# A change to a kernel

A Trainium2 kernel in raw Bass. Each change is traced through the code before it is run; then its result is given, and at the end why.

## The inputs

From the reference program:

~~~python
D_MODEL = 1024
BATCH = 1
SEQ = 512
DEPTH = 1
DEC_BATCH = 1
DEC_SEQ = 64
PAST_LEN = 512
CHUNK = 64
SSM_WIDTH = D_MODEL
SSM_GROUP = 16
SSM_GROUPS = SSM_WIDTH // SSM_GROUP
SSM_STATE = 64
N_HEADS = 16
HEAD_DIM = 64
N_KV_HEADS = 4
Q_PER_KV = N_HEADS // N_KV_HEADS
ATT_WIDTH = N_HEADS * HEAD_DIM
KV_WIDTH = N_KV_HEADS * HEAD_DIM
WINDOW = 128
WIN_CHUNKS = WINDOW // CHUNK
N_MEM = 256
X_HEADS = 4
X_HEAD_DIM = D_MODEL // X_HEADS
X_WIDTH = X_HEADS * X_HEAD_DIM
D_FF = 4 * D_MODEL
EPS = 1e-6
NEG_INF = -1e30
OFF_Q = SSM_WIDTH
OFF_K = OFF_Q + ATT_WIDTH
OFF_V = OFF_K + KV_WIDTH
OFF_GS = OFF_V + KV_WIDTH
OFF_GA = OFF_GS + D_MODEL
IN_WIDTH = OFF_GA + D_MODEL
kernel_name = "hybrid_s5_swa_streaming_step"
~~~

The reference program's inputs, by name, type and shape:

~~~text
x_prompt: float32 [1, 512, 1024]
x_sample: float32 [1, 64, 1024]
mem_prompt: float32 [1, 256, 1024]
cache_win_k: float32 [1, 1, 128, 4, 64]
cache_win_v: float32 [1, 1, 128, 4, 64]
state_ssm_re: float32 [1, 1, 64, 64]
state_ssm_im: float32 [1, 1, 64, 64]
cache_mem_k: float32 [1, 1, 256, 4, 256]
cache_mem_v: float32 [1, 1, 256, 4, 256]
norm_mix_pre: float32 [1, 1024]
norm_mix_post: float32 [1, 1024]
w_in: float32 [1, 1024, 4608]
ssm_a_re: float32 [1, 64, 64]
ssm_a_im: float32 [1, 64, 64]
ssm_log_dt: float32 [1, 64]
ssm_b_re: float32 [1, 64, 64, 16]
ssm_b_im: float32 [1, 64, 64, 16]
ssm_c_re: float32 [1, 64, 16, 64]
ssm_c_im: float32 [1, 64, 16, 64]
ssm_d: float32 [1, 1024]
w_glu: float32 [1, 1024, 1024]
attn_sinks: float32 [1, 16]
p_ssm: float32 [1, 1024, 1024]
p_att: float32 [1, 1024, 1024]
w_out: float32 [1, 1024, 1024]
norm_x_pre: float32 [1, 1024]
norm_x_post: float32 [1, 1024]
norm_mem: float32 [1, 1024]
w_xq: float32 [1, 1024, 1024]
w_xk: float32 [1, 1024, 1024]
w_xv: float32 [1, 1024, 1024]
w_xo: float32 [1, 1024, 1024]
norm_ff_pre: float32 [1, 1024]
norm_ff_post: float32 [1, 1024]
w_ff1: float32 [1, 1024, 4096]
w_ff2: float32 [1, 4096, 1024]
~~~

## The kernel

This version passes the check below. Parts that the changes do not touch are left out, as marked.

~~~python
import math
from contextlib import ExitStack
import concourse.bass as bass
from concourse import mybir
F32 = mybir.dt.float32
F32R = mybir.dt.float32r
I32 = mybir.dt.int32
ACT = mybir.ActivationFunctionType
ALU = mybir.AluOpType
AX = mybir.AxisListType
P = 128
D = 1024
KT = D // P
TP, TS = 512, 64
TT = TP + TS
HT = TT // 2
EPS = 1e-6
NMEM = 256
CH = 64
NKV, HD = 4, 64
KV = NKV * HD
PAIRS = 32
SB = 4
NB = TT // SB
# ... lines 25 to 31 left out
T_Z, T_PATT, T_GLU, T_PSSM, T_WOUT = 0, 36, 44, 52, 60
T_XK, T_XV, T_XQ, T_XO, T_FF = 68, 76, 84, 92, 100
QUARTERS = 4
T_END = T_FF + 16 * QUARTERS
AHEAD = 3
SSM_SLABS = {m: list(range(12 + 4 * m, 16 + 4 * m)) for m in range(-1, 5)}
SSM_SLABS[5], SSM_SLABS[6] = [32, 33], [34, 35]
G_MIX_PRE, G_MIX_POST, G_X_PRE, G_X_POST, G_MEM, G_FF_PRE, G_FF_POST, G_D = range(8)
# ... lines 40 to 43 left out
        self.eng, self.sem, self.base, self.k, self.i, self.per = eng, sem, 0, 0, None, 0
# ... lines 45 to 55 left out
def build(nc, a):
    ds = bass.ds
    ctx = ExitStack()
    with ctx:
        def at(off, name, shape, dt=F32):
            with ExitStack() as s:
                if off:
                    s.enter_context(nc.sbuf_tensor(f"below_{name}", [P, off // 4], F32))
                return s.enter_context(nc.sbuf_tensor(name, shape, dt))
# ... lines 65 to 67 left out
        N0 = W0 + 10 * KT * P * 4
        Z0 = N0 + 5 * TT * 4
        S0 = Z0 + 20 * TT * 4
        ident = at(0, "ident", [P, P])
        ones = at(512, "ones", [P, P])
        gains = at(1024, "gains", [P, 64])
        eps = at(1280, "eps", [P, 1])
# ... lines 75 to 84 left out
        rden = at(3712, "rden", [P, 2, 8])
        esink = at(3776, "esink", [P, 2, 8])
# ... lines 87 to 92 stand in the diff
        wraw = [at(W0 + s * 4096, f"wraw{s}", [P, KT, P]) for s in range(2)]
        wH = [at(W0 + (2 + s) * 4096, f"wH{s}", [P, KT, P], F32R) for s in range(4)]
# ... lines 95 to 101 stand in the diff
        xin = at(Q0, "xin", [P, 5, D])
        xn = at(Z0, "xn", [P, 2, D])
        xsq = [at(X0 + i * 4096, f"xsq{i}", [P, D]) for i in range(4)] + [at(N0, "xsq4", [P, D])]
# ... lines 105 to 144 left out
        bias = nxt("bias", [P, 8, 192])
# ... lines 146 to 151 left out
        ks = nxt("ks", [P, 2, 192])
# ... lines 153 to 157 left out
        cidi = at(S0, "cidi", [P, NB], I32)
        m1 = at(Q0, "m1", [P, KT, TT])
        bH = at(S0, "bH", [P, KT, TT], F32R)
        bL = at(S0 + KT * TT * 4, "bL", [P, KT, TT], F32R)
        gate = at(S0 + 36864, "gate", [P, 2, TT])
        gsig = at(S0 + 36864 + 2 * TT * 4, "gsig", [P, 2, TT])
# ... lines 164 to 170 stand in the diff
        mkT = at(S0 + 16384, "mkT", [P, KT, NMEM])
        smk = at(S0 + 24576, "smk", [P, 2, D])
        mvT = at(S0 + 32768, "mvT", [P, 2, NMEM])
        smkT = at(Q0, "smkT", [P, KT, NMEM])
        smv = at(Q0 + 8192, "smv", [P, 2, D])
        xq = at(Z0, "xq", [P, KT, TT])
        pc = [at(S0 + 32768 + b * 4096, f"pc{b}", [P, 4, NMEM]) for b in range(2)]
        ptc = at(S0 + 40960, "ptc", [P, 4, 2, P])
        yst = at(S0, "yst", [P, 5, D])
        gp = ctx.enter_context(nc.psum_tensor("gp", [P, 4, 512], F32))
        sp_ = ctx.enter_context(nc.psum_tensor("sp", [P, 4, 512], F32))
        x_copy = nc.dram_tensor("x_scratch", (P, KT * TT), F32).ap()
        gates = nc.dram_tensor("gates_scratch", (16, P, TT), F32).ap()
        def sem(name):
            return ctx.enter_context(nc.semaphore(name))
# ... lines 186 to 205 left out
        wl_done = sem("wl_done")
        gemm_done = sem("gemm_done")
        evac_act = sem("evac_act")
        evac_dve = sem("evac_dve")
        in_h = sem("in_h")
        in_l = sem("in_l")
        raw_ready = sem("raw_ready")
# ... lines 213 to 221 left out
        xt_cp = sem("xt_cp")
        g_ps = sem("g_ps")
# ... lines 224 to 230 stand in the diff
        disc_a = sem("disc_a")
        coef_ready = sem("coef_ready")
# ... lines 233 to 286 left out
        x_done = sem("x_done")
        yt_ps = sem("yt_ps")
        yt_cp = sem("yt_cp")
# ... lines 290 to 292 left out
        w_of = {n: a[n][0].rearrange("(k p) c -> p k c", p=P)
                for n in ("w_in", "p_att", "w_glu", "p_ssm", "w_out", "w_xk", "w_xv", "w_xq", "w_xo", "w_ff1")}
# ... lines 295 to 303 stand in the diff
            def load_w(t, s, src):
                if not isinstance(t, int) or t >= 2:
                    sp.wait_ge(wl_done, t - 1)
                sp.dma_start(wraw[s][:], src).then_inc(w_loaded[s], 16)
            for i, (t0, n) in enumerate(tok):
                src = a["x_prompt"][0, t0:t0 + n, :] if i < 4 else a["x_sample"][0]
                sp.dma_start(xin[0:n, i, :], src).then_inc(x_loaded[i], 16)
# ... lines 311 to 315 left out
            for i, name in enumerate(("ssm_a_re", "ssm_a_im", None, "state_ssm_re", "state_ssm_im")):
                if name:
                    src = a[name][0] if len(a[name].shape) == 3 else a[name][0, 0]
                    sp.dma_start(st5[:, i, :], src.rearrange("(r g) p -> r (g p)", g=2)).then_inc(st5_loaded, 16)
# ... lines 320 to 335 left out
            for t0, name in ((T_PATT, "p_att"), (T_GLU, "w_glu"), (T_PSSM, "p_ssm"), (T_WOUT, "w_out"), (T_XK, "w_xk"),
                             (T_XV, "w_xv"), (T_XQ, "w_xq"), (T_XO, "w_xo")):
                for j in range(8):
                    load_w(t0 + j, j % 2, w_of[name][:, :, j * P:(j + 1) * P])
                    if t0 == T_PATT and j >= 3:
                        load_gate = j - 3
                        if load_gate == 0:
                            for s in range(2):
                                sp.wait_ge(gate_stored[s], 16 * 8)
                            sp.wait_ge(att_done, 9)
                            sp.wait_ge(y_ps, 8)
                            sp.dma_start(x[:].rearrange("p k c -> p (k c)"), x_copy).then_inc(x_back, 16)
                        if load_gate >= 2:
                            sp.wait_ge(gsig_ready, load_gate - 1)
                        sp.dma_start(gate[:, load_gate % 2], gates[8 + load_gate]).then_inc(gate_loaded[load_gate % 2], 16)
                    if t0 == T_GLU and j < 7:
                        n = 5 + j
                        sp.wait_ge(gsig_ready, n - 1)
                        sp.dma_start(gate[:, n % 2], gates[8 + n if n < 8 else n - 8]).then_inc(gate_loaded[n % 2], 16)
                    if (t0 == T_PSSM and j >= 6) or (t0 == T_WOUT and j < 2):
# ... lines 356 to 366 stand in the diff
                        sp.wait_ge(gemm_done, T_XK)
                        sp.dma_start(smk[:], a["cache_mem_k"][0, 0].rearrange("(m p) h d -> p m (h d)", p=P)).then_inc(smk_loaded, 16)
                        sp.dma_start(smv[:], a["cache_mem_v"][0, 0].rearrange("(m p) h d -> p m (h d)", p=P)).then_inc(smv_loaded, 16)
            with sp.Fori(0, QUARTERS) as q:
                for j in range(8):
                    load_w(T_FF + 16 * q + j, j % 2, w_of["w_ff1"][:, :, ds(1024 * q + j * P, P)])
                for j in range(8):
                    load_w(T_FF + 8 + 16 * q + j, j % 2, w_ff2[:, ds(8 * q, 8), j * P:(j + 1) * P])
            for h in range(2):
                sp.wait_ge(yt_cp, 4 * (h + 1))
                c = slice(512 * h, 512 * (h + 1))
                sp.dma_start(a["y_prompt"][0].rearrange("(t p) c -> p t c", p=P)[:, :, c], yst[:, 0:4, c]).then_inc(stored, 16)
                sp.dma_start(a["y_sample"][0][:, c], yst[0:TS, 4, c]).then_inc(stored, 16)
            sp.wait_ge(stored, 16 * 6)
            sp.wait_ge(state_stored, 16 * 8)
            sp.wait_ge(mem_stored, 16 * 2)
        @block.gpsimd
        def _(pool):
# ... lines 385 to 479 left out
            def queries(n, b):
                if not isinstance(n, int) or n >= 2:
                        pool.wait_ge(s_ps, n - 1)
                for half in range(2):
                    for par in range(2):
                        src = z[64 * par:64 * par + 64, 8:16, ds(CH * n, CH)] \
                            .rearrange("p (s h j) q -> p h s j q", s=2, j=2)[:, half]
                        dst = qc[b][64 * half:64 * half + 64].rearrange("p (s h a) j q -> p h a s j q", s=2, h=2)[:, half, par]
                        last = g.tensor_copy(dst, src)
                        if (half, par) != (1, 1):
                            seq(last)
                last.then_inc(qc_ready, 1)
# ... lines 492 to 497 stand in the diff
            s_ = nc.scalar
            def split_h(t, j):
                w, s = j % 2, j % 4
                act.wait_ge(w_loaded[w], 8 * (t - w) + 16)
                if not isinstance(t, int) or t >= 4:
                    act.wait_ge(gemm_done, t - 3)
                s_.activation(wH[s][:], wraw[w][:], ACT.Copy).then_inc(wh_done, 1)
            def result(j):
                return gp[:, 2 * (j % 2):2 * (j % 2) + 2, 0:HT]
            def halves(ap):
                return ap.rearrange("p (h c) -> p h c", h=2)
# ... lines 509 to 517 left out
            def row_h(i):
                t0, n = tok[i]
# ... lines 520 to 523 left out
                last.then_inc(xh_done, 1) if i < 4 else last.then_inc(in_h, KT)
# ... lines 525 to 527 left out
            s_.activation(gains[:], sp_[:, 3, 0:64], ACT.Copy).then_inc(g_cp, 1)
            act.wait_ge(g_cp, 1)
            for i in range(5):
                row_h(i)
                if i < 3:
                    row_root(i + 2)
# ... lines 534 to 549 stand in the diff
                act.wait_ge(raw_ready, n_raw[0])
                s_.activation(dst, src, ACT.Copy).then_inc(in_h, 1)
            def evac_z(t, j):
                act.wait_ge(gemm_done, t + 1)
                dst = halves(z[:, t, :]) if isinstance(t, int) else halves(z[:, ds(t, 1), :].rearrange("p o c -> p (o c)"))
                s_.activation(dst, result(j), ACT.Copy).then_inc(evac_act, 1)
            for t in range(8):
                split_h(t + AHEAD, t + AHEAD)
                if t == 0:
                    act.wait_ge(st_ps, 1)
                    s_.activation(dz[:, 0:5, :], sp_[:, 3, 0:160].rearrange("p (i r) -> p i r", i=5), ACT.Copy).then_inc(st_cp, 1)
                if t == 1:
                    act.wait_ge(st_ps, 2)
                    for c in range(2):
                        for q in range(2):
                            src = sp_[0:64, 2 * c + q, :].rearrange("p (r g k) -> p g r k", g=2, k=16)
# ... lines 566 to 579 left out
                for i in {3: (0, 1), 4: (2, 3), 5: (4,)}.get(t, ()):
                    t0, n = tok[i]
                    for kh in range(2):
                        act.wait_ge(xt_ps, 2 * i + kh + 1)
                        src = sp_[:, (2 * i + kh) % 4, :].rearrange("p (k c) -> p k c", k=4)[:, :, 0:n]
# ... lines 585 to 591 left out
            def u_build(m, b):
# ... lines 593 to 595 left out
                for j in range(PB):
                    src = z[32 * j:32 * j + 32, ds(m, 1), :].rearrange("p o (c s) -> p (o s) c", s=SB)
# ... lines 598 to 628 left out
            with nc.allow_non_contiguous_dma(reason="16 sinks, once"):
                for j in range(2):
                    src = a["attn_sinks"][0].rearrange("(r j p) -> j r p", j=2, p=2)[j]
# ... lines 632 to 717 left out
            def mem_norm(i):
                act.wait_ge(mem_loaded[i], 16)
                if i == 1:
                    act.wait_ge(mm_ps, 1)
                seq(s_.activation(memn[:], memr[:], ACT.Square, accum_out=memss[:, i:i + 1]))
                s_.activation(memss[:, 2 + i:3 + i], memss[:, i:i + 1], ACT.Sqrt, bias=eps[:, 0:1], scale=1.0 / D) \
                  .then_inc(mn_ready, 1)
            def mem_cut(i):
                act.wait_ge(mm_ps, i + 1)
                for k in range(KT):
                    last = s_.activation(mmH[:, k, i * P:(i + 1) * P], sp_[:, 2 + k // 4, (k % 4) * P:(k % 4 + 1) * P],
                                         ACT.Copy, scale=gains[:, 8 * G_MEM + k:8 * G_MEM + k + 1])
                last.then_inc(mmh_done, 1)
            for j in range(8):
                t = T_WOUT + j
                split_h(t + AHEAD, j + AHEAD)
# ... lines 734 to 744 stand in the diff
                if t >= T_XV + 2:
                    act.wait_ge(kvt_ps, t - T_XK - 1)
                dst = mkT[:, j, :] if t < T_XV else mvT[:, j % 2, :]
                s_.activation(dst, gp[:, 2 * (j % 2), 0:NMEM], ACT.Copy).then_inc(evac_act, 1)
# ... lines 749 to 763 stand in the diff
                              sp_[:, 2 + i % 2, :].rearrange("p (k c) -> p k c", k=2), ACT.Copy).then_inc(smk_cp, 1)
            act.wait_ge(kvt_cp, 16)
# ... lines 766 to 775 stand in the diff
                if i >= 2:
                    act.wait_ge(xpt_ps, 2 * i - 2)
                for h in range(4):
                    last = s_.activation(pc[i % 2][0:n, h, :], gp[0:n, 2 * (i % 2) + h // 2, (h % 2) * NMEM:(h % 2 + 1) * NMEM],
                                         ACT.Exp, bias=negm[0:n, i % 2, h:h + 1], scale=1.0 / 16,
                                         accum_out=den[0:n, i % 2, h:h + 1])
                last.then_inc(xp_ready, 1)
            def cross_out(i):
                t0, n = tok[i]
# ... lines 785 to 787 left out
                s_.activation(ptc[:, 0:2, :, 0:n].rearrange("p h m q -> p (h m) q"),
                              sp_[:, 0, :].rearrange("p (i q) -> p i q", i=4)[:, :, 0:n], ACT.Copy).then_inc(xpt_cp, 1)
                act.wait_ge(xpt_ps, 2 * i + 2)
                s_.activation(ptc[:, 2:4, :, 0:n].rearrange("p h m q -> p (h m) q"),
                              sp_[:, 1, :].rearrange("p (i q) -> p i q", i=4)[:, :, 0:n], ACT.Copy).then_inc(xpt_cp, 1)
# ... lines 793 to 795 left out
                s_.activation(aH[:, :, t0:t0 + n].rearrange("p (b k) q -> p b k q", b=2),
                              sp_[:, 2:4, :].rearrange("p b (k q) -> p b k q", k=4)[:, :, :, 0:n], ACT.Copy).then_inc(ca_h, 1)
# ... lines 798 to 800 left out
                cross_out(i)
# ... lines 802 to 830 stand in the diff
            ff(QUARTERS - 1, True)
            root(5)
# ... lines 833 to 840 stand in the diff
            v = nc.vector
            def split_l(t, j):
                w, s = j % 2, j % 4
                dve.wait_ge(wh_done, t + 1)
                v.tensor_tensor(wL[s][:], wraw[w][:], wH[s][:], ALU.subtract).then_inc(wl_done, 1)
            def result(j):
                return gp[:, 2 * (j % 2):2 * (j % 2) + 2, 0:HT]
            def halves(ap):
                return ap.rearrange("p (h c) -> p h c", h=2)
            n_in = [0]
            def cut_l(dst, src, h):
                n_in[0] += 1
                dve.wait_ge(in_h, n_in[0])
                v.tensor_tensor(dst, src, h, ALU.subtract).then_inc(in_l, 1)
# ... lines 855 to 864 left out
            def row_l(i):
                t0, n = tok[i]
# ... lines 867 to 873 left out
                last.then_inc(xl_done, 1) if i < 4 else last.then_inc(in_l, KT)
# ... lines 875 to 881 left out
            n_in[0] = KT
            split_l(2, 2)
            dve.wait_ge(st5_loaded, 80)
            v.tensor_copy(st5[:, 2, :].rearrange("r (g p) -> r g p", g=2),
# ... lines 886 to 918 stand in the diff
                seq(v.tensor_tensor(out, x0, x1, op))
            for t in range(8):
                split_l(t + AHEAD, t + AHEAD)
# ... lines 922 to 1139 left out
            for j in range(8):
# ... lines 1141 to 1144 left out
                dve.wait_ge(evac_dve, 8 + j + 1)
                dve.wait_ge(in_l, n_in[0])
                v.tensor_tensor(raw[:, j % 2], sq[:, j % 2], m1[:, j, :], ALU.add).then_inc(raw_ready, 1)
                cut_l(bL[:, j, :], raw[:, j % 2], bH[:, j, :])
            def mem_scale(i):
                dve.wait_ge(mn_ready, i + 1)
                seq(v.reciprocal(memss[:, 4 + i:5 + i], memss[:, 2 + i:3 + i]))
                v.tensor_scalar(memn[:], memr[:], memss[:, 4 + i:5 + i], None, ALU.mult).then_inc(memr_used, 1)
            def mem_cut(i):
                dve.wait_ge(mmh_done, i + 1)
                for k in range(KT):
                    c = slice(i * P, (i + 1) * P)
                    last = v.scalar_tensor_tensor(mmL[:, k, c], sp_[:, 2 + k // 4, (k % 4) * P:(k % 4 + 1) * P],
                                                  gains[:, 8 * G_MEM + k:8 * G_MEM + k + 1], mmH[:, k, c],
                                                  ALU.mult, ALU.subtract)
# ... lines 1160 to 1169 stand in the diff
                v.tensor_copy(dst[:, :, (i % 8) * P:(i % 8 + 1) * P],
                              sp_[:, 2 + i % 2, 0:2 * P].rearrange("p (m c) -> p m c", m=2)).then_inc(kvt_cp, 1)
            split_l(T_XK + 3, 3)
            def beside_post(k):
# ... lines 1174 to 1190 stand in the diff
                if i:
                    dve.wait_ge(xm_ready, i)
                if i >= 2:
                    dve.wait_ge(xp_ready, i - 1)
                ps = gp[0:n, 2 * (i % 2):2 * (i % 2) + 2, :].rearrange("p b (h c) -> p b h c", h=2)
# ... lines 1196 to 1207 left out
            for i in range(5):
# ... lines 1209 to 1212 left out
                t0, n = tok[i]
                dve.wait_ge(ca_h, i + 1)
                c = slice(t0, t0 + n)
                v.tensor_tensor(aL[:, :, c].rearrange("p (b k) q -> p b k q", b=2),
                                sp_[:, 2:4, :].rearrange("p b (k q) -> p b k q", k=4)[:, :, :, 0:n],
                                aH[:, :, c].rearrange("p (b k) q -> p b k q", b=2), ALU.subtract).then_inc(ca_l, 1)
            for j in range(8):
                split_l(T_XO + j + AHEAD, j + AHEAD)
# ... lines 1221 to 1238 stand in the diff
                        split_l(t + AHEAD, j + AHEAD)
                    dve.wait_ge(gemm_done, t + 1)
                    v.tensor_tensor(halves(o[:, j, :]), halves(o[:, j, :]), result(j), ALU.add).then_inc(evac_dve, 1)
# ... lines 1242 to 1249 stand in the diff
            tr = nc.tensor.transpose
            def gemm(t, j, xh, xl, free, ready=None, cols=((0, HT), (HT, HT))):
                pe.wait_ge(wl_done, t + 1)
                if free is not None:
                    pe.wait_ge(*free)
                s, b = j % 4, 2 * (j % 2)
                for k in range(KT):
                    if ready is not None:
                        pe.wait_ge(in_l, ready + k + 1)
                    for w, y in ((wH[s], xh), (wH[s], xl), (wL[s], xh)):
                        for h, (c0, n) in enumerate(cols):
                            last = mm(gp[:, b + h, 0:n], w[:, k, :], y[:, k, c0:c0 + n],
                                      start=(k == 0 and w is wH[s] and y is xh),
                                      stop=(k == KT - 1 and w is wL[s]))
                last.then_inc(gemm_done, 1)
            pe.wait_ge(const_ready, 1)
            pe.wait_ge(vecs_loaded, 128)
            tr(sp_[:, 3, 0:64], vecs[:], ident[0:64, 0:64]).then_inc(g_ps, 1)
            for i, (t0, n) in enumerate(tok):
# ... lines 1269 to 1272 left out
                    pe.wait_ge(xl_done, i - 1)
                for k in range(KT):
# ... lines 1275 to 1287 stand in the diff
            for t in range(8):
                z_slab(t, t, IN_X0 if t == 0 else None)
# ... lines 1290 to 1345 left out
            def outputs(m, b, last_one=False):
# ... lines 1347 to 1349 left out
                for j in range(PB):
                    dst = sp_[:, j // 2, (j % 2) * NB:(j % 2 + 1) * NB]
# ... lines 1352 to 1422 left out
            def band_step(n, b, wide, narrow, v_wide, v_narrow, scores):
# ... lines 1424 to 1449 left out
                for i in range(8):
                    dst = sp_[:, 2, i * HD:(i + 1) * HD]
# ... lines 1452 to 1473 left out
            for j in range(8):
                free = (s_read, 9) if j < 2 else (evac_dve, j - 1)
                gemm(T_PATT + j, j, aH, aL, free, IN_ATT if j == 0 else None)
            for j in range(8):
                free = (evac_dve, 8 + j - 1) if j < 2 else (evac_act, ACT_BEFORE[T_GLU] + j - 1)
                gemm(T_GLU + j, j, bH, bL, free, IN_Y if j == 0 else None)
            for j in range(8):
                free = (evac_act, ACT_BEFORE[T_PSSM] + j - 1) if j < 2 else (evac_dve, 8 + j - 1)
                gemm(T_PSSM + j, j, aH, aL, free, IN_Y2 if j == 0 else None)
            def mem_turn(i):
                pe.wait_ge(memr_used, i + 1)
                if i:
                    pe.wait_ge(mml_done, i)
                for k in range(KT):
                    last = tr(sp_[:, 2 + k // 4, (k % 4) * P:(k % 4 + 1) * P], memn[:, k * P:(k + 1) * P], ident[:])
                last.then_inc(mm_ps, 1)
# ... lines 1490 to 1500 stand in the diff
                    pe.wait_ge(kvt_cp, i - 1)
                src = mkT[:, i, :] if i < 8 else mvT[:, i % 2, :]
                for m in range(2):
                    last = tr(sp_[:, 2 + i % 2, m * P:(m + 1) * P], src[:, m * P:(m + 1) * P], ident[:])
                last.then_inc(kvt_ps, 1)
            pe.wait_ge(mml_done, 2)
            for j in range(16):
# ... lines 1508 to 1515 stand in the diff
                if i < 2:
                    pe.wait_ge(kvt_cp, 15 + i)
                else:
                    pe.wait_ge(smk_cp, i - 1)
                for k in range(2):
                    for m in range(2):
                        c = (2 * i + k) * P
# ... lines 1523 to 1534 stand in the diff
                    for d in range(2):
                        last = mm(gp[0:n, 2 * (i % 2) + h // 2, (h % 2) * NMEM:(h % 2 + 1) * NMEM],
                                  xq[:, 2 * h + d, t0:t0 + n], keys[:, 2 * h + d, :], start=(d == 0), stop=(d == 1))
# ... lines 1538 to 1566 left out
            pe.wait_ge(ca_l, 5)
            pe.wait_ge(xp_ready, 5)
# ... lines 1569 to 1599 stand in the diff
        "cache_mem_k", "cache_mem_v", "norm_mix_pre", "norm_mix_post", "w_in", "ssm_a_re", "ssm_a_im", "ssm_log_dt",
        "ssm_b_re", "ssm_b_im", "ssm_c_re", "ssm_c_im", "ssm_d", "w_glu", "attn_sinks", "p_ssm", "p_att", "w_out",
# ... lines 1602 to 1623 left out
~~~

## The check

Each version is built for the chip and then run in the instruction-level simulator with its race detector on. The run must end, and the outputs must be finite and agree with the reference within bounds. A version can fail by a data race, a semaphore race, a deadlock, NaN or inf, wrong values, a read of memory that it has not written, or a refusal by the build. The simulator fills memory that was never written with NaN and refuses most reads of bytes that still belong to an earlier tile.

## Change 1, to the kernel above

~~~diff
--- before.py
+++ after.py
@@ -87,6 +87,7 @@
         memss = at(3840, "memss", [P, 8])
         mxw = at(3872, "mxw", [P, 8])
         xss = at(3904, "xss", [P, 3, 8])
+        rms = at(4032, "rms", [P, 2, 8])
         x = at(X0, "x", [P, KT, TT])
         aH = at(A0, "aH", [P, KT, TT], F32R)
         aL = at(A0 + KT * TT * 4, "aL", [P, KT, TT], F32R)
@@ -95,7 +96,7 @@
         wL = [at(W0 + (6 + s) * 4096, f"wL{s}", [P, KT, P], F32R) for s in range(4)]
         sq = at(N0, "sq", [P, 2, TT])
         raw = at(N0 + 2 * TT * 4, "raw", [P, 2, TT])
-        rstd = at(N0 + 4 * TT * 4, "rstd", [P, TT])
+        acc = at(N0 + 4 * TT * 4, "acc", [P, TT])
         z = at(Z0, "z", [P, 20, TT])
         Q0 = Z0 + 8 * TT * 4
         K0 = Z0 + 16 * TT * 4
@@ -164,7 +165,8 @@
         o = at(Z0, "o", [P, KT, TT])
         mmH = at(K0, "mmH", [P, KT, NMEM], F32R)
         mmL = at(S0 + 36864, "mmL", [P, KT, NMEM], F32R)
-        memr = at(S0 + 45056, "memr", [P, D])
+        memr = at(S0 + 46080, "memr", [P, D])
+        rs = at(S0 + 50176, "rs", [P, TT])
         memn = at(N0 + 2 * TT * 4, "memn", [P, D])
         mk = at(S0, "mk", [P, 2, D])
         mv = at(S0 + 8192, "mv", [P, 2, D])
@@ -224,7 +226,14 @@
         g_cp = sem("g_cp")
         sq_ready = sem("sq_ready")
         sq_used = sem("sq_used")
+        x4_used = sem("x4_used")
+        sum_ps = sem("sum_ps")
         root_ready = sem("root_ready")
+        rinv_ready = sem("rinv_ready")
+        rstd_ps = sem("rstd_ps")
+        rs_ready = sem("rs_ready")
+        o_zero = sem("o_zero")
+        x_part = sem("x_part")
         st_ps = sem("st_ps")
         st_cp = sem("st_cp")
         disc_v = sem("disc_v")
@@ -295,9 +304,15 @@
         w_ff2 = a["w_ff2"][0].rearrange("(k p) c -> p k c", p=P)
         tok = [(i * P, min(P, TT - i * P)) for i in range(5)]
         IN_X0, IN_ATT, IN_Y, IN_Y2, IN_MIX, IN_X1, IN_X2, IN_FF = (8 * n for n in range(8))
-        ACT_BEFORE = {T_Z: 0, T_PATT: 36, T_GLU: 36, T_PSSM: 44, T_WOUT: 44, T_XK: 52, T_XQ: 68, T_XO: 76, T_FF: 76}
-        DVE_BEFORE = {T_Z: 0, T_PATT: 0, T_GLU: 8, T_PSSM: 8, T_WOUT: 16, T_XK: 16, T_XQ: 16, T_XO: 16, T_FF: 24}
-        N_SQ = 8
+        N_RAW = 16
+        ACT_BEFORE = {T_Z: 0, T_PATT: 36, T_GLU: 36, T_PSSM: 44, T_WOUT: 44, T_XK: 52, T_XQ: 68}
+        DVE_BEFORE = {T_Z: 0, T_PATT: 0, T_GLU: 8, T_PSSM: 8, T_WOUT: 16, T_XK: 16, T_XQ: 16, T_XO: 24, T_FF: 32}
+        TG = 96
+        NTG = TT // TG
+        ADDS = {1: 0, 2: 7, 3: 14, 5: 21}
+        XD = {1: 0, 3: 8, 5: 16}
+        SUM_BANK = {1: 0, 2: 0, 3: 2, 4: 2, 5: 2}
+        SQUARES = {1: 0, 2: 8, 3: 16, 4: 24, 5: 32}
         block = ctx.enter_context(nc.Block())
         @block.sync
         def _(sp):
@@ -356,11 +371,9 @@
                         n = (6 + j if t0 == T_PSSM else 14 + j)
                         sp.wait_ge(gsig_ready, n - 1)
                         sp.dma_start(gate[:, n % 2], gates[n - 8]).then_inc(gate_loaded[n % 2], 16)
-                    if t0 == T_WOUT and j in (3, 6):
-                        i = j // 3 - 1
-                        if i == 0:
-                            sp.wait_ge(evac_dve, 16)
-                        else:
+                    if t0 == T_WOUT and j in (0, 3):
+                        i = j // 3
+                        if i == 1:
                             sp.wait_ge(memr_used, 1)
                         sp.dma_start(memr[:], a["mem_prompt"][0, i * P:(i + 1) * P, :]).then_inc(mem_loaded[i], 16)
                     if t0 == T_XK and j == 4:
@@ -492,6 +505,20 @@
                 pool.wait_ge(qc_ready, n + 1)
             for n in range(9):
                 queries(n, n % 2)
+            def sum_squares(n):
+                for k in range(1, KT):
+                    pool.wait_ge(sq_ready, SQUARES[n] + k + 1)
+                    g.tensor_tensor(acc[:], acc[:], sq[:, k % 2], ALU.add).then_inc(sq_used, 1)
+                    pool.wait_ge(sq_used, ADDS[n] + k)
+            sum_squares(1)
+            sum_squares(2)
+            sum_squares(3)
+            for k in range(KT):
+                pool.wait_ge(x_part, k + 1)
+                g.tensor_tensor(x[:, k, :], x[:, k, :], raw[:, k % 2, :], ALU.add).then_inc(x_done, 1)
+            pool.wait_ge(x_done, 16)
+            g.memset(o[:], 0.0).then_inc(o_zero, 1)
+            sum_squares(5)
         @block.scalar
         def _(act):
             seq = Chain(act, act_seq)
@@ -534,16 +561,28 @@
                 if i in (1, 2):
                     split_h(i - 1, i - 1)
             split_h(2, 2)
-            n_sq = [0]
-            def square(src, k):
-                if n_sq[0] >= 2:
-                    act.wait_ge(sq_used, n_sq[0] - 1)
+            def square(n, src, k):
+                if k == 0:
+                    if n > 1:
+                        act.wait_ge(sum_ps, n - 1)
+                    s_.activation(acc[:], src, ACT.Square).then_inc(sq_ready, 1)
+                else:
+                    if k > 2:
+                        act.wait_ge(sq_used, ADDS[n] + k - 2)
+                    s_.activation(sq[:, k % 2], src, ACT.Square).then_inc(sq_ready, 1)
+            def square_for_pe(src, k):
+                if k >= 2:
+                    act.wait_ge(x4_used, k - 1)
                 s_.activation(sq[:, k % 2], src, ACT.Square).then_inc(sq_ready, 1)
-                n_sq[0] += 1
             def root(n):
-                act.wait_ge(sq_used, 8 * n)
-                s_.activation(halves(rstd[:]), sp_[:, 0:2, 0:HT], ACT.Sqrt, bias=eps[:, 0:1], scale=1.0 / D) \
+                act.wait_ge(sum_ps, n)
+                s_.activation(rms[0:TG, 0, 0:NTG], sp_[0:TG, SUM_BANK[n], HT:HT + NTG], ACT.Sqrt, bias=eps[0:TG, 0:1], scale=1.0 / D) \
                   .then_inc(root_ready, 1)
+            def keep_rstd(n, i):
+                act.wait_ge(rstd_ps, n)
+                s_.activation(halves(rs[:]), sp_[:, 0:2, 0:HT], ACT.Copy).then_inc(rs_ready, 1)
+            def cut_x(gain, k):
+                s_.activation(aH[:, k, :], x[:, k, :], ACT.Copy, scale=gains[:, 8 * gain + k:8 * gain + k + 1]).then_inc(in_h, 1)
             n_raw = [0]
             def cut_h(dst, src):
                 n_raw[0] += 1
@@ -734,11 +773,11 @@
                 act.wait_ge(gemm_done, t + 1)
                 s_.activation(halves(o[:, j, :]), result(j), ACT.Copy).then_inc(evac_act, 1)
                 act.wait_ge(evac_act, ACT_BEFORE[T_WOUT] + j + 1)
-                square(o[:, j, :], j)
+                square(1, o[:, j, :], j)
+                if j in (0, 3):
+                    mem_norm(j // 3)
                 if j in (2, 5):
-                    mem_norm(j // 3)
-                if j in (4, 7):
-                    mem_cut((j - 4) // 3)
+                    mem_cut(j // 3)
             root(1)
             def evac_mem(t, j):
                 act.wait_ge(gemm_done, t + 1)
@@ -749,15 +788,15 @@
             for j in range(16):
                 t = T_XK + j
                 split_h(t + AHEAD, j + AHEAD)
-                if 1 <= j <= KT:
-                    act.wait_ge(x_done, j)
-                    square(x[:, j - 1, :], j - 1)
                 evac_mem(t, j % 8)
-                if j == KT:
+                if 2 <= j < 2 + KT:
+                    act.wait_ge(x_done, j - 1)
+                    cut_x(G_X_PRE, j - 2)
+                    square(2, x[:, j - 2, :], j - 2)
+                if j == 12:
                     root(2)
-                if j > KT:
-                    cut_h(aH[:, j - KT - 1, :], raw[:, (j - KT - 1) % 2, :])
-            cut_h(aH[:, KT - 1, :], raw[:, (KT - 1) % 2, :])
+                if j == 14:
+                    keep_rstd(2, 1)
             for i in range(4):
                 act.wait_ge(smk_ps, i + 1)
                 s_.activation(smkT[:, 2 * i:2 * i + 2, :],
@@ -766,10 +805,7 @@
             act.dma_start(a["mem_k_prompt"][0, 0].rearrange("(m p) h d -> p m (h d)", p=P), mk[:]).then_inc(mem_stored, 16)
             act.dma_start(a["mem_v_prompt"][0, 0].rearrange("(m p) h d -> p m (h d)", p=P), mv[:]).then_inc(mem_stored, 16)
             for j in range(8):
-                t = T_XQ + j
-                split_h(t + AHEAD, j + AHEAD)
-                act.wait_ge(gemm_done, t + 1)
-                s_.activation(halves(xq[:, j, :]), result(j), ACT.Copy).then_inc(evac_act, 1)
+                split_h(T_XQ + j + AHEAD, j + AHEAD)
             def cross_soft(i):
                 n = tok[i][1]
                 act.wait_ge(xm_ready, i + 1)
@@ -802,29 +838,30 @@
             for j in range(8):
                 split_h(T_XO + j + AHEAD, j + AHEAD)
                 act.wait_ge(evac_dve, DVE_BEFORE[T_XO] + j + 1)
-                square(o[:, j, :], j)
+                square(3, o[:, j, :], j)
             root(3)
             for k in range(KT):
                 act.wait_ge(x_done, 8 + k + 1)
-                square(x[:, k, :], k)
+                cut_x(G_FF_PRE, k)
+                square_for_pe(x[:, k, :], k)
             root(4)
-            for k in range(KT):
-                cut_h(aH[:, k, :], raw[:, k % 2, :])
+            keep_rstd(4, 2)
             def ff(q, last_one):
                 for j in range(8):
                     t = T_FF + 16 * q + j
                     split_h(t + AHEAD, j + AHEAD)
-                    act.wait_ge(gemm_done, t + 1)
-                    s_.activation(halves(raw[:, j % 2]), result(j), ACT.Relu).then_inc(evac_act, 1)
-                    act.wait_ge(raw_ready, n_raw[0] + 8 * q + j + 1)
+                    act.wait_ge(evac_dve, DVE_BEFORE[T_FF] + 16 * q + j + 1)
+                    act.wait_ge(in_l, IN_FF + 8 * q + j - 1)
+                    s_.activation(sq[:, j % 2], raw[:, j % 2], ACT.Square).then_inc(raw_ready, 1)
+                    act.wait_ge(raw_ready, N_RAW + 8 * q + j + 1)
                     s_.activation(bH[:, j, :], sq[:, j % 2], ACT.Copy).then_inc(in_h, 1)
                 for j in range(8):
                     t = T_FF + 8 + 16 * q + j
                     if not last_one or j + AHEAD < 8:
                         split_h(t + AHEAD, j + AHEAD)
                     if last_one:
-                        act.wait_ge(evac_dve, DVE_BEFORE[T_FF] + 8 * q + j + 1)
-                        square(o[:, j, :], j)
+                        act.wait_ge(evac_dve, DVE_BEFORE[T_FF] + 16 * q + 8 + j + 1)
+                        square(5, o[:, j, :], j)
             act.wait_ge(mem_stored, 16 * 2)
             with act.Fori(0, QUARTERS - 1) as q:
                 ff(q, False)
@@ -833,8 +870,8 @@
             for k in range(KT):
                 act.wait_ge(yt_ps, k + 1)
                 s_.activation(yst[:, 0:4, k * P:(k + 1) * P],
-                              sp_[:, 2 * (k % 2), :].rearrange("p (t c) -> p t c", t=4), ACT.Copy)
-                s_.activation(yst[0:TS, 4, k * P:(k + 1) * P], sp_[0:TS, 2 * (k % 2) + 1, 0:P], ACT.Copy).then_inc(yt_cp, 1)
+                              gp[:, 2 * (k % 2), :].rearrange("p (t c) -> p t c", t=4), ACT.Copy)
+                s_.activation(yst[0:TS, 4, k * P:(k + 1) * P], gp[0:TS, 2 * (k % 2) + 1, 0:P], ACT.Copy).then_inc(yt_cp, 1)
         @block.vector
         def _(dve):
             seq = Chain(dve, dve_seq)
@@ -886,33 +923,41 @@
                           dz[0:PAIRS, 31, 0:2].unsqueeze(2).broadcast_to([PAIRS, 2, 64])).then_inc(dt_ready, 1)
             def inverse(n):
                 dve.wait_ge(root_ready, n)
-                seq(v.reciprocal(rstd[:], rstd[:]))
-            def apply(gain, k):
-                v.scalar_tensor_tensor(raw[:, k % 2, :], x[:, k, :], gains[:, 8 * gain + k:8 * gain + k + 1], rstd[:],
-                                       ALU.mult, ALU.mult).then_inc(raw_ready, 1)
-            def pre_norm(n, gain, between=None):
+                v.reciprocal(rms[0:TG, 1, 0:NTG], rms[0:TG, 0, 0:NTG]).then_inc(rinv_ready, 1)
+            def scaled(n, gain, k):
+                return v.scalar_tensor_tensor(halves(raw[:, k % 2, :]), halves(o[:, k, :]),
+                                              gains[:, 8 * gain + k:8 * gain + k + 1], sp_[:, 0:2, 0:HT], ALU.mult, ALU.mult)
+            def cut_x(gain, k):
+                n_in[0] += 1
+                dve.wait_ge(in_h, n_in[0])
+                v.scalar_tensor_tensor(aL[:, k, :], x[:, k, :], gains[:, 8 * gain + k:8 * gain + k + 1], aH[:, k, :],
+                                       ALU.mult, ALU.subtract).then_inc(in_l, 1)
+            def post_norm(n, gain, pre, between=None):
                 inverse(n)
-                for k in range(KT + 1):
-                    if k < KT:
-                        if k >= 2:
-                            dve.wait_ge(in_l, n_in[0])
-                        apply(gain, k)
-                    if k:
-                        cut_l(aL[:, k - 1, :], raw[:, (k - 1) % 2, :], aH[:, k - 1, :])
-                    if between:
-                        between(k)
-            def post_norm(n, gain, between=None):
-                inverse(n)
+                dve.wait_ge(rstd_ps, n)
                 for k in range(KT):
                     if k >= 2:
-                        dve.wait_ge(x_done, 8 * (n // 2) + k - 1)
-                    seq(v.scalar_tensor_tensor(raw[:, k % 2, :], o[:, k, :], gains[:, 8 * gain + k:8 * gain + k + 1],
-                                               rstd[:], ALU.mult, ALU.mult))
+                        dve.wait_ge(x_done, XD[n] + k - 1)
+                    seq(scaled(n, gain, k))
                     if n == 1 and k == 0:
                         dve.wait_ge(x_back, 16)
                     v.tensor_tensor(x[:, k, :], x[:, k, :], raw[:, k % 2, :], ALU.add).then_inc(x_done, 1)
+                    if pre is not None and k:
+                        cut_x(pre, k - 1)
                     if between:
                         between(k)
+                if pre is not None:
+                    cut_x(pre, KT - 1)
+            def post_norm_with_pool(n, gain, pre):
+                inverse(n)
+                dve.wait_ge(rstd_ps, n)
+                for k in range(KT):
+                    if k >= 2:
+                        dve.wait_ge(x_done, XD[n] + k - 1)
+                    scaled(n, gain, k).then_inc(x_part, 1)
+                    if k:
+                        cut_x(pre, k - 1)
+                cut_x(pre, KT - 1)
             def d(i):
                 return dz[:, i]
             def tt(out, x0, x1, op):
@@ -1160,10 +1205,10 @@
                 last.then_inc(mml_done, 1)
             for j in range(8):
                 split_l(T_WOUT + j + AHEAD, j + AHEAD)
+                if j in (0, 3):
+                    mem_scale(j // 3)
                 if j in (2, 5):
-                    mem_scale(j // 3)
-                if j in (4, 7):
-                    mem_cut((j - 4) // 3)
+                    mem_cut(j // 3)
             def kv_out(i):
                 dve.wait_ge(kvt_ps, i + 1)
                 dst = mk if i < 8 else mv
@@ -1174,17 +1219,20 @@
                 split_l(T_XK + k + 1 + AHEAD, k + 1 + AHEAD)
                 if k:
                     kv_out(k - 1)
-            def beside_pre(k):
-                if k < 7:
-                    split_l(T_XK + k + 9 + AHEAD, k + 9 + AHEAD)
-                    kv_out(k + 8)
-                    if k == 6:
-                        kv_out(15)
-            post_norm(1, G_MIX_POST, beside_post)
-            kv_out(7)
-            pre_norm(2, G_X_PRE, beside_pre)
+            post_norm(1, G_MIX_POST, G_X_PRE, beside_post)
+            for j in range(9, 16):
+                split_l(T_XK + j + AHEAD, j + AHEAD)
+                kv_out(j - 2)
+                if j == 12:
+                    inverse(2)
+            kv_out(14)
+            kv_out(15)
+            dve.wait_ge(rs_ready, 1)
             for j in range(8):
-                split_l(T_XQ + j + AHEAD, j + AHEAD)
+                t = T_XQ + j
+                split_l(t + AHEAD, j + AHEAD)
+                dve.wait_ge(gemm_done, t + 1)
+                v.tensor_tensor(halves(xq[:, j, :]), result(j), halves(rs[:]), ALU.mult).then_inc(evac_dve, 1)
             def cross_max(i):
                 n = tok[i][1]
                 dve.wait_ge(xs_ps, i + 1)
@@ -1221,18 +1269,23 @@
                 dve.wait_ge(gemm_done, T_XO + j + 1)
                 v.tensor_copy(halves(o[:, j, :]), result(j)).then_inc(evac_dve, 1)
             dve.wait_ge(evac_dve, DVE_BEFORE[T_FF])
-            post_norm(3, G_X_POST)
-            pre_norm(4, G_FF_PRE)
-            seq(v.memset(o[:], 0.0))
+            post_norm_with_pool(3, G_X_POST, G_FF_PRE)
+            inverse(4)
+            dve.wait_ge(o_zero, 1)
+            dve.wait_ge(rs_ready, 2)
             def ff(q, last_one):
+                def finish(j):
+                    dve.wait_ge(in_h, n_in[0] + 8 * q + j + 1)
+                    v.tensor_tensor(bL[:, j, :], sq[:, j % 2], bH[:, j, :], ALU.subtract).then_inc(in_l, 1)
                 for j in range(8):
                     t = T_FF + 16 * q + j
+                    dve.wait_ge(gemm_done, t + 1)
+                    if j >= 2:
+                        dve.wait_ge(raw_ready, N_RAW + 8 * q + j - 1)
+                    v.scalar_tensor_tensor(halves(raw[:, j % 2]), result(j), 0.0, halves(rs[:]), ALU.max, ALU.mult) \
+                     .then_inc(evac_dve, 1)
                     split_l(t + AHEAD, j + AHEAD)
-                    dve.wait_ge(evac_act, ACT_BEFORE[T_FF] + 8 * q + j + 1)
-                    dve.wait_ge(in_l, n_in[0] + 8 * q + j)
-                    v.tensor_tensor(sq[:, j % 2], raw[:, j % 2], raw[:, j % 2], ALU.mult).then_inc(raw_ready, 1)
-                    dve.wait_ge(in_h, n_in[0] + 8 * q + j + 1)
-                    v.tensor_tensor(bL[:, j, :], sq[:, j % 2], bH[:, j, :], ALU.subtract).then_inc(in_l, 1)
+                    finish(j)
                 for j in range(8):
                     t = T_FF + 8 + 16 * q + j
                     if not last_one or j + AHEAD < 8:
@@ -1242,8 +1295,8 @@
             with dve.Fori(0, QUARTERS - 1) as q:
                 ff(q, False)
             ff(QUARTERS - 1, True)
-            dve.wait_ge(evac_dve, DVE_BEFORE[T_FF] + 8 * QUARTERS)
-            post_norm(5, G_FF_POST)
+            dve.wait_ge(evac_dve, DVE_BEFORE[T_FF] + 16 * QUARTERS)
+            post_norm(5, G_FF_POST, None)
         @block.tensor
         def _(pe):
             mm = nc.tensor.matmul
@@ -1275,13 +1328,23 @@
                     last = tr(sp_[:, (2 * i + k // 4) % 4, (k % 4) * P:(k % 4) * P + n], xn[0:n, i % 2, k * P:(k + 1) * P],
                               ident[0:n, 0:n])
                 last.then_inc(xnt_ps, 1)
-            n_sq = [0]
-            def stats(k):
-                n_sq[0] += 1
-                pe.wait_ge(sq_ready, n_sq[0])
-                for h in range(2):
-                    last = mm(sp_[:, h, 0:HT], ones[:], sq[:, k % 2, h * HT:(h + 1) * HT], start=(k == 0), stop=(k == KT - 1))
-                last.then_inc(sq_used, 1)
+            def sums(n):
+                pe.wait_ge(sq_used, ADDS[n] + KT - 1)
+                for i in range(NTG):
+                    last = mm(sp_[0:TG, SUM_BANK[n], HT + i:HT + i + 1], acc[:, i * TG:(i + 1) * TG], ones[:, 0:1], start=True, stop=True)
+                last.then_inc(sum_ps, 1)
+            def sum_on_pe(n, k):
+                pe.wait_ge(sq_ready, SQUARES[n] + k + 1)
+                for i in range(NTG):
+                    last = mm(sp_[0:TG, SUM_BANK[n], HT + i:HT + i + 1], sq[:, k % 2, i * TG:(i + 1) * TG], ones[:, 0:1],
+                              start=(k == 0 and i == 0), stop=(k == KT - 1 and i == NTG - 1), skip_group_check=True)
+                last.then_inc(x4_used, 1) if k < KT - 1 else last.then_inc(sum_ps, 1)
+            def spread(n):
+                pe.wait_ge(rinv_ready, n)
+                for i in range(NTG):
+                    last = mm(sp_[:, i // 3, (i % 3) * TG:(i % 3 + 1) * TG], rms[0:TG, 1, i:i + 1].broadcast_to([TG, P]),
+                              ident[0:TG, 0:TG], start=True, stop=True)
+                last.then_inc(rstd_ps, 1)
             def z_slab(t, j, ready=None):
                 free = None if isinstance(t, int) and t < 2 else (evac_act, t - 1)
                 gemm(t, j, aH, aL, free, ready)
@@ -1490,11 +1553,8 @@
             for j in range(8):
                 free = (evac_dve, 16 + j - 1) if j < 2 else (evac_act, ACT_BEFORE[T_WOUT] + j - 1)
                 gemm(T_WOUT + j, j, bH, bL, free, IN_MIX if j == 0 else None)
-                if j:
-                    stats(j - 1)
-                if j in (3, 6):
-                    mem_turn(j // 3 - 1)
-            stats(7)
+                if j in (1, 4):
+                    mem_turn(j // 3)
             def kv_turn(i):
                 pe.wait_ge(evac_act, ACT_BEFORE[T_XK] + i + 1)
                 if i >= 2:
@@ -1508,8 +1568,10 @@
                 gemm(T_XK + j, j, mmH, mmL, (evac_act, ACT_BEFORE[T_XK] + j - 1), None, ((0, NMEM),))
                 if j:
                     kv_turn(j - 1)
-                if 1 <= j <= KT:
-                    stats(j - 1)
+                if j in (0, 12):
+                    sums(1 if j == 0 else 2)
+                if j in (1, 13):
+                    spread(1 if j == 1 else 2)
             kv_turn(15)
             pe.wait_ge(smk_loaded, 16)
             for i in range(4):
@@ -1523,12 +1585,13 @@
                         last = tr(sp_[:, 2 + i % 2, (2 * k + m) * P:(2 * k + m + 1) * P], smk[:, m, c:c + P], ident[:])
                 last.then_inc(smk_ps, 1)
             for j in range(8):
-                gemm(T_XQ + j, j, aH, aL, (evac_act, ACT_BEFORE[T_XQ] + j - 1), IN_X1 if j == 0 else None)
+                free = (evac_act, ACT_BEFORE[T_XQ] + j - 1) if j < 2 else (evac_dve, DVE_BEFORE[T_XQ] + j - 1)
+                gemm(T_XQ + j, j, aH, aL, free, IN_X1 if j == 0 else None)
             def cross_scores(i):
                 t0, n = tok[i]
                 keys = mkT if i < 4 else smkT
                 if i < 2:
-                    pe.wait_ge(evac_act, ACT_BEFORE[T_XO])
+                    pe.wait_ge(evac_dve, DVE_BEFORE[T_XO])
                 else:
                     pe.wait_ge(xp_ready, i - 1)
                 for h in range(4):
@@ -1569,31 +1632,64 @@
             for j in range(8):
                 free = None if j < 2 else (evac_dve, DVE_BEFORE[T_XO] + j - 1)
                 gemm(T_XO + j, j, aH, aL, free)
-                if j:
-                    stats(j - 1)
-            stats(7)
-            for k in range(KT):
-                stats(k)
+            sums(3)
+            spread(3)
+            def parts(t, j, xh, xl, ks):
+                s, b = j % 4, 2 * (j % 2)
+                for k in ks:
+                    for w, y in ((wH[s], xh), (wH[s], xl), (wL[s], xh)):
+                        for h in range(2):
+                            last = mm(gp[:, b + h, 0:HT], w[:, k, :], y[:, k, h * HT:(h + 1) * HT],
+                                      start=(k == 0 and w is wH[s] and y is xh),
+                                      stop=(k == KT - 1 and w is wL[s]))
+                if ks[-1] == KT - 1:
+                    last.then_inc(gemm_done, 1)
+            def begin(t, s):
+                pe.wait_ge(wl_done, t + 1)
+                pe.wait_ge(evac_dve, DVE_BEFORE[T_FF] + s - 1)
+            def ff_first(q, sums_too):
+                t = T_FF + 16 * q
+                for j in range(2):
+                    begin(t + j, 16 * q + j)
+                for k in range(KT):
+                    pe.wait_ge(in_l, IN_X2 + k + 1)
+                    for j in range(2):
+                        parts(t + j, j, aH, aL, [k])
+                    if sums_too:
+                        sum_on_pe(4, k)
             def ff(q, last_one):
-                for j in range(8):
-                    free = (evac_dve, DVE_BEFORE[T_FF] + 8 * q + j - 1) if j < 2 else (evac_act, ACT_BEFORE[T_FF] + 8 * q + j - 1)
-                    gemm(T_FF + 16 * q + j, j, aH, aL, free, IN_FF - 8 if j == 0 else None)
-                for j in range(8):
-                    free = (evac_act, ACT_BEFORE[T_FF] + 8 * q + 8 + j - 1) if j < 2 else (evac_dve, DVE_BEFORE[T_FF] + 8 * q + j - 1)
-                    gemm(T_FF + 8 + 16 * q + j, j, bH, bL, free, IN_FF + 8 * q if j == 0 else None)
-                    if last_one and j:
-                        stats(j - 1)
-            with pe.Fori(0, QUARTERS - 1) as q:
+                t = T_FF + 16 * q
+                for j in range(2, 8):
+                    begin(t + j, 16 * q + j)
+                    parts(t + j, j, aH, aL, range(KT))
+                for j in range(2):
+                    begin(t + 8 + j, 16 * q + 8 + j)
+                    for k in range(KT - 2):
+                        if j == 0:
+                            pe.wait_ge(in_l, IN_FF + 8 * q + k + 1)
+                        parts(t + 8 + j, j, bH, bL, [k])
+                for j in range(2):
+                    for k in (KT - 2, KT - 1):
+                        if j == 0:
+                            pe.wait_ge(in_l, IN_FF + 8 * q + k + 1)
+                        parts(t + 8 + j, j, bH, bL, [k])
+                for j in range(2, 8):
+                    begin(t + 8 + j, 16 * q + 8 + j)
+                    parts(t + 8 + j, j, bH, bL, range(KT))
+            ff_first(0, True)
+            spread(4)
+            ff(0, False)
+            with pe.Fori(1, QUARTERS) as q:
+                ff_first(q, False)
                 ff(q, False)
-            ff(QUARTERS - 1, True)
-            stats(7)
-            pe.wait_ge(root_ready, 5)
+            sums(5)
+            spread(5)
             for k in range(KT):
                 pe.wait_ge(x_done, 16 + k + 1)
                 if k >= 2:
                     pe.wait_ge(yt_cp, k - 1)
                 for i, (t0, n) in enumerate(tok):
-                    dst = sp_[0:n, 2 * (k % 2) + i // 4, (i % 4) * P:(i % 4 + 1) * P]
+                    dst = gp[0:n, 2 * (k % 2) + i // 4, (i % 4) * P:(i % 4 + 1) * P]
                     last = tr(dst, x[:, k, t0:t0 + n], ident[:])
                 last.then_inc(yt_ps, 1)
 _INS = ["x_prompt", "x_sample", "mem_prompt", "cache_win_k", "cache_win_v", "state_ssm_re", "state_ssm_im",
~~~

### Trace

1. The diff, in order.
- Buffers: new `rms` at 4032 (64 bytes), `acc` in the bytes of `rstd`, `memr` moved to S0+46080, and `rs` at S0+50176.
- Semaphores: eight new ones. The tables `ADDS`, `XD`, `SUM_BANK`, `SQUARES`, `N_RAW` are new, and `DVE_BEFORE` is renumbered.
- sync: `memr` loads move to T_WOUT j 0 and 3, and the `evac_dve` 16 wait goes.
- Pool: adds squares into `acc`, adds `x` for norm 3, and zeroes `o`.
- ACT: squares, `cut_x`, `keep_rstd`, a new FF square, and `yst` from `gp`.
- DVE: `scaled` reads PSUM, `xq` and FF evacuation multiply by `rs`.
- PE: `sums`, `sum_on_pe`, `spread`, split FF gemms, and final transposes into `gp`.

2. Space. `xss` ends at 3904+96=4000 and `rms` covers 4032..4096. X0 is 5120, on a line that is left out. With X 18432, A 36864, W 40960, N 11520 and Z 46080, S0 is 158976. `rs` ends at S0+52480=211456. The limit after the descriptor scratch is about 208 KiB, so about 1,400 bytes remain.

3. Does the early `memr` load hit live bytes? `gate` plus `gsig` fill S0+36864..46080, and `memr` now begins exactly at 46080, so the dropped wait is no longer needed for `gsig`. Sync has passed `att_done` 9, `y_ps` 8 and `wl_done` 59. The `nxt` buffers there are left out; the printed waits place their attention and scan readers earlier. `mmL` ends at 45056. `memn` overlaps `raw`, yet `mem_norm(0)` follows `gemm_done` 61, which needed `in_l` 40, so all cuts of `raw` are over.

4. Can the memory chain at WOUT lock up? Sync at j=3 issues load 63, then waits `memr_used` 1. DVE gives it at j=0 after `split_l(63)`, whose load is already issued, and after ACT's `mem_norm(0)`. PE turns at j=1, both cuts come at j=2, the second norm at j=3 waits `mm_ps` 1, and the second turn at j=4 waits `mml_done` 1. No cycle.

5. Squares. ACT's k=0 writes `acc`; k=1 writes sq[1], k=2 sq[0], and k=3 waits `sq_used` ADDS+1, the reader of sq[1]. Pool waits `sq_ready` SQUARES+k+1 and then its own completion, which the Trainium skill's GPSIMD reference wants only across cores. Each round gives 7: 7, 14, 21, 28, matching ADDS. Later rounds wait `sum_ps` n-1, which follows all seven adds and the PE read of `acc`. Norm 4 gives 8 `sq_ready`, hence SQUARES[5]=32. Its slots wait `x4_used` k-1.

6. Are the sums right? `acc[:, 96i:96i+96]` stationary by one column of ones gives [96,1] at column 288+i. Six such columns cover 576 tokens. Each has start and stop, nothing accumulates, so the clearing of the bank's bits loses no data. `spread` multiplies the broadcast column by `ident[0:96,0:96]`, so every partition gets token t's value; i=0..2 fill bank 0 to 288 and i=3..5 fill bank 1, matching `halves`.

7. `sum_on_pe` starts only at k=0, i=0. Columns 1..5 of k=0 find clear bits and overwrite; later k add. This is the idiom in the Trainium skill's PSUM page. No other PE write touches bank 2 while it is open, since the FF matmuls use `gp`.

8. Bank conflicts. During norm 1 DVE reads banks 0 and 1; PE uses `gp` and banks 2 and 3. `sums(2)` in bank 0 needs `sq_used` 14, hence `x_done` 8, which follows the last `scaled`. During norm 3 the concurrent PE sums go to bank 2. `spread(4)` waits `rinv_ready` 4, behind the last cut. `scaled` has one PSUM tensor input, as allowed. Final transposes in `gp` wait `x_done` 17, behind all evacuations.

9. XK deadlock test. DVE at k=1 does `cut_x(0)`, needing ACT j=2 past `evac_mem(70)`; that needs `wl_done` 71, already given. In general cut k-1 needs split 69+k while 71+k is done, and the PE needs `kvt_cp` k-2, earlier too. The last cut needs gemm 77 and split 79 is done. At j=12, PE runs gemm 80, `kv_turn(11)` (needs `kvt_cp` 10, given at DVE j=11), `sums(2)`; ACT roots; DVE inverts; PE spreads at j=13 after `kv_turn(12)` (`kvt_cp` 11, given before the inverse). ACT keeps `rs` at j=14. It closes.

10. XQ. `evac_dve` stands at 16 and rises to 24, matching T_XO; XO takes it to 32. gp reuse waits 16+j-1, and j=0,1 wait the ACT count 67,68. Multiplying the product by `rs` is valid because the token factor commutes. `rs` lies above `ptc`'s end at 45056.

11. Norm 3. Pool adds k after `x_part` k+1 and gives `x_done` 9..16. DVE reuses raw[k%2] after `x_done` 8+k-1. `aH` and `aL` are overwritten only after `sum_ps` 3, behind the XO gemms. The memset waits `x_done` 16, so all reads of `o` are over; DVE waits `o_zero`. The three phases of `x_done` increments are ordered through `x_part` and `o_zero`.

12. FF, q=0. `begin` needs `wl_done` 101 and 102; XO split through 102, so 103 is available too. Evacuation j=0 gives `evac_dve` 33, ACT squares, `raw_ready` 17, bH, then `in_h` 57 and bL. ACT's sq[0] rewrite at j=2 waits `in_l` 57. DVE's raw[0] rewrite waits `raw_ready` 17. A previous quarter's slots are freed by `finish(7)`.

13. FF second half. `begin(t+9, 9)` waits `evac_dve` 40, evacuation 7, and `wl_done` t+10, from `split_l(t+9)` at DVE j=6. Neither needs a second-half matmul. k=6,7 then wait `in_l` 63, 64. `split_l(t+11)` wants `gemm_done` t+8, and `finish(7)` precedes it. The two interleaved groups are in different banks, each starts at k=0 and ends at k=7, and t%4 equals j%4 since T_FF=100.

14. Middle and end quarters. q=1: begin waits 32+16-1=47, 48, matching eight plus eight increments. bH rewrites follow the new quarter's gemm, behind the old quarter's last. The final square waits 32+48+8+j+1 and `sum_ps` 4. The last wait is 96. Values keep the form (relu(y)·rs)², as required.

15. Weighing. No printed line leaves a count or order open. The riskiest access is the early `memr` DMA over bytes whose former owners are partly left out; it closes against `gsig` by the new offset 46080 and against attention by `att_done` 9. The next is `sum_on_pe`, closed by its single start. The forecast is a pass, with residual doubt over the hidden layout.

Verdict before the run: it passes the check (chance of passing: 80 in 100).

### Result

The version passed the check. It also gave the right result on a Trainium2 chip.

## Why change 1 passed

A near version failed with a data race:

~~~text
PsumBankConflict: PSUM bank conflict (core 0): PE WRITE(sp) and the earlier DVE READ(sp) both use PSUM bank 4, partitions 0-31, and nothing orders them: the earlier instruction is DVE instruction #835 and engine PE is only synchronized with DVE instructions through #834.
[cut]
~~~

From that version to this one:

~~~diff
--- before.py
+++ after.py
@@ -312,4 +312,5 @@
         ADDS = {1: 0, 2: 7, 3: 14, 5: 21}
         XD = {1: 0, 3: 8, 5: 16}
+        SUM_BANK = {1: 0, 2: 0, 3: 2, 4: 2, 5: 2}
         SQUARES = {1: 0, 2: 8, 3: 16, 4: 24, 5: 32}
         block = ctx.enter_context(nc.Block())
@@ -576,5 +577,5 @@
             def root(n):
                 act.wait_ge(sum_ps, n)
-                s_.activation(rms[0:TG, 0, 0:NTG], sp_[0:TG, 0, HT:HT + NTG], ACT.Sqrt, bias=eps[0:TG, 0:1], scale=1.0 / D) \
+                s_.activation(rms[0:TG, 0, 0:NTG], sp_[0:TG, SUM_BANK[n], HT:HT + NTG], ACT.Sqrt, bias=eps[0:TG, 0:1], scale=1.0 / D) \
                   .then_inc(root_ready, 1)
             def keep_rstd(n, i):
@@ -1331,10 +1332,10 @@
                 pe.wait_ge(sq_used, ADDS[n] + KT - 1)
                 for i in range(NTG):
-                    last = mm(sp_[0:TG, 0, HT + i:HT + i + 1], acc[:, i * TG:(i + 1) * TG], ones[:, 0:1], start=True, stop=True)
+                    last = mm(sp_[0:TG, SUM_BANK[n], HT + i:HT + i + 1], acc[:, i * TG:(i + 1) * TG], ones[:, 0:1], start=True, stop=True)
                 last.then_inc(sum_ps, 1)
             def sum_on_pe(n, k):
                 pe.wait_ge(sq_ready, SQUARES[n] + k + 1)
                 for i in range(NTG):
-                    last = mm(sp_[0:TG, 0, HT + i:HT + i + 1], sq[:, k % 2, i * TG:(i + 1) * TG], ones[:, 0:1],
+                    last = mm(sp_[0:TG, SUM_BANK[n], HT + i:HT + i + 1], sq[:, k % 2, i * TG:(i + 1) * TG], ones[:, 0:1],
                               start=(k == 0 and i == 0), stop=(k == KT - 1 and i == NTG - 1), skip_group_check=True)
                 last.then_inc(x4_used, 1) if k < KT - 1 else last.then_inc(sum_ps, 1)
~~~

The easiest place to break is the overlap in norm 3. `scaled` reads `sp_[:, 0:2, 0:HT]` for each k, while the PE already runs `ff_first(0, True)` and its `sum_on_pe(4, k)`.

The first such sum waits for `in_l` 49 (IN_X2 = 48, plus 1) and `sq_ready` 25. `in_l` 49 comes from `cut_x(0)`, which DVE issues after `scaled` k=1. Nothing the PE has waited on covers `scaled` k=2.

`SUM_BANK = {1: 0, 2: 0, 3: 2, 4: 2, 5: 2}` sends those sums to `sp` bank 2, which DVE does not read there.

The near version wrote `sp_[0:TG, 0, ...]`. Its message gives PE WRITE(sp) against an earlier DVE READ(sp) in PSUM bank 4, with order known only through #834. `gp` takes four banks, so bank 4 is likely `sp` bank 0. #834 is likely `cut_x(0)` and #835 `scaled` k=2; the message names neither.

The rule is in the PSUM page and the message: two engines must be ordered per bank and quadrant, so separate columns (288 to 293 against 0 to 287) do not help.

Norms 1 and 2 may stay in bank 0: `sums(2)` waits `sq_used` 14, hence `x_done` 8, after the last `scaled` of norm 1.

The trace in hindsight. The forecast was right. Step 8 decided it: "During norm 3 the concurrent PE sums go to bank 2" is the very property that the near version lacked, though the step did not show why bank 0 would be unordered. Step 7 closed the other half, one start for the open group. Step 1 miscounts the semaphores: the diff adds seven (`x4_used`, `sum_ps`, `rinv_ready`, `rstd_ps`, `rs_ready`, `o_zero`, `x_part`), not eight, since `root_ready` was there before. Nothing later rests on that count. Step 15 ranks the early `memr` load as the riskiest access; the near run points to the sums beside `scaled`. Steps 2 and 3 rested on left-out lines (X0 and the `nxt` buffers). The pass settles the doubt about space and shows no conflict over the `memr` bytes.

To carry over. When a norm's statistics are summed on the PE while DVE still reads the previous norm's broadcast from PSUM, compare banks rather than columns, and find which DVE read the PE's last wait really covers.
